# A change to a kernel

A Trainium2 kernel in Tile. Each change is traced through the code before it is run; then its result is given, and at the end why.

## The inputs

From the reference program:

~~~python
D_MODEL = 1024
BATCH = 1
SEQ = 2048
DEPTH = 1
DEC_BATCH = 8
DEC_SEQ = 1
PAST_LEN = 512
PAGE_SIZE = 128
D_MIX = D_MODEL
D_ATT = D_MIX // 2
D_CHK = D_MIX - D_ATT
HEAD_DIM = 64
N_HEADS = D_ATT // HEAD_DIM
CHUNK = 128
CH_GROUP = 128
N_GROUPS = D_CHK // CH_GROUP
Q_BLOCK = 128
EPS = 1e-6
SCALE = HEAD_DIM ** -0.5
SPLIT_IDX = (D_ATT, 2 * D_ATT, 3 * D_ATT, 3 * D_ATT + N_HEADS, 4 * D_ATT + N_HEADS,
             4 * D_ATT + N_HEADS + D_CHK, 4 * D_ATT + N_HEADS + 2 * D_CHK)
D_IN = 4 * D_ATT + N_HEADS + 3 * D_CHK
kernel_name = 'hymba_fox_chunk_gmlp_decode_step'
_drawn_inputs = setup_inputs
def setup_inputs(seed: int = 0) -> dict:
    key = jax.random.key(seed)
    ks = jax.random.split(key, 16)
    f32 = jnp.float32
    n_pages = PAST_LEN // PAGE_SIZE
    n_used = DEC_BATCH * n_pages
    n_phys = n_used + (n_used + 3) // 4
    nrm = jax.random.normal
    x_prompt = nrm(ks[0], (BATCH, SEQ, D_MODEL), f32)
    x_sample = nrm(ks[1], (DEC_BATCH, DEC_SEQ, D_MODEL), f32)
    cache_k = nrm(ks[2], (DEPTH, n_phys, PAGE_SIZE, N_HEADS, HEAD_DIM), f32)
    cache_v = nrm(ks[3], (DEPTH, n_phys, PAGE_SIZE, N_HEADS, HEAD_DIM), f32)
    cache_logf = jax.nn.log_sigmoid(3.0 + nrm(ks[4], (DEPTH, n_phys, PAGE_SIZE, N_HEADS), f32))
    page_table = jax.random.permutation(ks[5], n_phys)[:n_used].reshape(DEC_BATCH, n_pages).astype(jnp.int32)
    g_norm = 1.0 + 0.02 * nrm(ks[6], (DEPTH, D_MODEL), f32)
    w_in = nrm(ks[7], (DEPTH, D_MODEL, D_IN), f32) * D_MODEL ** -0.5
    b_f = 3.0 + 0.5 * nrm(ks[8], (DEPTH, N_HEADS), f32)
    g_q = 1.0 + 0.02 * nrm(ks[9], (DEPTH, HEAD_DIM), f32)
    g_k = 1.0 + 0.02 * nrm(ks[10], (DEPTH, HEAD_DIM), f32)
    g_v = 1.0 + 0.02 * nrm(ks[11], (DEPTH, D_CHK), f32)
    w_s = nrm(ks[12], (DEPTH, N_GROUPS, CHUNK, CHUNK), f32) * CHUNK ** -0.5
    b_s = 1.0 + 0.1 * nrm(ks[13], (DEPTH, N_GROUPS, CHUNK), f32)
    w_out = nrm(ks[14], (DEPTH, D_MIX, D_MODEL), f32) * D_MIX ** -0.5
    return {'x_prompt': x_prompt, 'x_sample': x_sample, 'cache_k': cache_k, 'cache_v': cache_v,
            'cache_logf': cache_logf, 'page_table': page_table, 'g_norm': g_norm, 'w_in': w_in,
            'b_f': b_f, 'g_q': g_q, 'g_k': g_k, 'g_v': g_v, 'w_s': w_s, 'b_s': b_s, 'w_out': w_out}
def setup_inputs(seed=0):
    import zlib
    import numpy as np
    out = dict(_drawn_inputs(seed))
    spreads = {}
    factors = {'cache_logf': 3.08, 'g_norm': 2.721, 'g_q': 25.047, 'g_v': 7.463}
    for name, (base, spread) in spreads.items():
        noise = np.random.default_rng([zlib.crc32(name.encode()), seed]).standard_normal(out[name].shape)
        drawn = base * np.exp(spread * noise) if base else spread * noise
        out[name] = __import__('jax').numpy.asarray(drawn.astype(out[name].dtype))
    for name, factor in factors.items():
        out[name] = (out[name] * factor).astype(out[name].dtype)
    return out
~~~

## The kernel

This version passes the check below. Parts that the changes do not touch are left out, as marked.

~~~python
from contextlib import ExitStack
import concourse.bass as bass
import concourse.tile as tile
from concourse import bass_utils, mybir
from concourse.masks import make_identity
from concourse._compat import with_exitstack
F32 = mybir.dt.float32
F32R = mybir.dt.float32r
BF16 = mybir.dt.bfloat16
I32 = mybir.dt.int32
AF = mybir.ActivationFunctionType
ALU = mybir.AluOpType
AX = mybir.AxisListType
PSUM = bass.MemoryType.PSUM
DRAM = bass.MemoryType.DRAM
P = 128
SEQ = 2048
D = 1024
KT = D // P
NT = SEQ // P
NH = 8
HD = 64
NG = 4
EPS = 1e-6
SCALE = HD ** -0.5
BIG = 1e30
DB = 8
NPG = 4
D_IN = 3592
OQ, OK, OV, OF = 0, 512, 1024, 1536
OZA, OU, OGV, OZC = 1544, 2056, 2568, 3080
NCP = 2
FILL = 0.42
LAG = 4600.0
AVLAG = 3
WK = 10
FGAP = 3000.0
NSC = 3
NTP = 2
NAV = 2
KB0 = (0, 4, 12, 24)
QCS = (0, 1, 2, 3)
POOLSUM = (1, 3)
MLEAD = 1.5
MOFF = 0.2
ACLAG = 4000.0
DEC = 10
@with_exitstack
def hymba_step(ctx, tc, x_prompt, x_sample, cache_k, cache_v, cache_logf, page_table, g_norm, w_in,
               b_f, g_q, g_k, g_v, w_s, b_s, w_out,
               y_prompt, y_sample, k_prompt, v_prompt, logf_prompt,
               k_sample, v_sample, logf_sample, gv_sample):
    nc = tc.nc
# ... lines 54 to 70 left out
    const = ctx.enter_context(tc.tile_pool(name="const", bufs=1))
    big = ctx.enter_context(tc.tile_pool(name="big", bufs=16))
    med = ctx.enter_context(tc.tile_pool(name="med", bufs=11))
    wk = ctx.enter_context(tc.tile_pool(name="wk", bufs=WK))
    sm = ctx.enter_context(tc.tile_pool(name="sm", bufs=12))
    dr = ctx.enter_context(tc.tile_pool(name="dr", bufs=1, space=DRAM))
    cnt = [0]
    def tname(t):
        cnt[0] += 1
        return f"{t}_{cnt[0]}"
    def s8(dt=F32, t="s8"):
        return big.tile([P, 2048], dt, tag="s8", name=tname(t))
    def s4(dt=F32, t="s4"):
        return med.tile([P, D], dt, tag="s4", name=tname(t))
    def raw2():
        return med.tile([P, 512], F32, tag="raw", bufs=3, name=tname("raw"))
    def s2(dt=F32, t="s2"):
        return wk.tile([P, 512], dt, tag="t2", name=tname(t))
    def small(n):
        return sm.tile([P, 8], F32, tag="sm", name=tname("sm"))[:, :n]
    pool_of = {}
    def bank(tag, n=512):
        pool, bufs = pool_of[tag]
        return pool.tile([P, n], F32, tag=tag, bufs=bufs, name=tname(tag))
    class Pe:
        clock = 0.0
        waiting = []
        given = 0
    def pe(ns):
        Pe.clock += ns
    def later(ns, fn):
        Pe.given += 1
        Pe.waiting.append((Pe.clock + ns, Pe.given, fn))
        Pe.waiting.sort(key=lambda w_: w_[:2])
    def pump(all_=False):
        while Pe.waiting and (all_ or Pe.waiting[0][0] <= Pe.clock):
            Pe.waiting.pop(0)[2]()
    def mm(out, lhsT, rhs, start, stop, ns):
        nc.tensor.matmul(out, lhsT, rhs, start=start, stop=stop)
        pe(ns)
    def transpose(out, in_, idn):
        nc.tensor.transpose(out, in_, idn)
        pe(109)
    ctx.enter_context(tc.manual_schedule(engines={mybir.EngineType.PE}))
    ident = const.tile([P, P], F32, name="ident")
    make_identity(nc, ident)
    identb = const.tile([P, P], BF16, name="identb")
# ... lines 118 to 122 left out
    maskb = const.tile([P, 2, P], BF16, name="maskb")
# ... lines 124 to 129 left out
    mhalf = const.tile([P, 8], F32, name="mhalf")
    nc.gpsimd.memset(mhalf, -0.5)
    zero1 = const.tile([P, 1], F32, name="zero1")
    nc.gpsimd.memset(zero1, 0.0)
    pt_sb = const.tile([1, DB * NPG], I32, name="pt_sb")
    nc.gpsimd.dma_start(pt_sb, page_table.rearrange("b n -> (b n)").unsqueeze(0))
    gT = const.tile([P, KT], F32, name="gT")
    nc.scalar.dma_start(gT, g_norm[0].rearrange("(k p) -> p k", p=P), allow_slow_non_contiguous=True)
    gqk = const.tile([P, 2, HD], F32, name="gqk")
# ... lines 139 to 141 left out
    bfb = const.tile([P, NH], F32, name="bfb")
    nc.gpsimd.dma_start(bfb, b_f[0].partition_broadcast(P))
    gvT = const.tile([P, NG], F32, name="gvT")
    nc.gpsimd.dma_start(gvT, g_v[0].rearrange("(g c) -> c g", g=NG), allow_slow_non_contiguous=True)
    bsb = const.tile([P, NG, P], F32, name="bsb")
    nc.gpsimd.dma_start(bsb.rearrange("p g t -> p (g t)"),
                        b_s[0].rearrange("g t -> (g t)").partition_broadcast(P))
    w00 = const.tile([DB, NG], F32, name="w00")
    nc.gpsimd.dma_start(w00, w_s[0][:, 0, 0].partition_broadcast(DB), allow_slow_non_contiguous=True)
    fz_all = const.tile([P, NT, NH], F32, name="fz_all")
    last = const.tile([NH, 4], F32, name="last")
    kbias = const.tile([P, NH, 40], F32, name="kbias")
    qref = const.tile([P, NH, 4], F32, name="qref")
    wst = s4(F32R, "wst").rearrange("s (g t) -> s g t", g=NG)
    hTs = const.tile([P, KT, 40], F32R, name="hTs")
    qk_hi = dr.tile([2 * 512, SEQ], F32, name="qk_hi")
    qk_lo = dr.tile([2 * 512, SEQ], F32, name="qk_lo")
    v_st = dr.tile([SEQ, NH, P], F32, name="v_st")
    mixT = dr.tile([512, SEQ], F32, name="mixT")
    mT = dr.tile([512, SEQ], F32, name="mT")
    zT = dr.tile([512, SEQ], F32, name="zT")
    aT = dr.tile([2, 512, SEQ], F32, name="aT")
    cT = dr.tile([NH, SEQ], F32, name="cT")
    rT = dr.tile([NH, SEQ], F32, name="rT")
    p_s = dr.tile([DB, D_IN], F32, name="p_s")
    q_s = dr.tile([DB, 512], F32, name="q_s")
    ones_d = dr.tile([2, SEQ], F32, name="ones_d")
    mrow = dr.tile([NH, 2, SEQ], F32, name="mrow")
    lastd = dr.tile([NH, 4], F32, name="lastd")
    tiny = dr.tile([3, DB, NH], F32, name="tiny")
    def rstd_of(ss, n, rows, inv_n):
        r = small(n)[:rows]
        nc.gpsimd.tensor_scalar(r, ss, inv_n, EPS, op0=ALU.mult, op1=ALU.add)
        nc.gpsimd.tensor_tensor(r, r, mhalf[:rows, :n], op=ALU.pow)
        return r
    def split(hi, lo, src, eng):
        if eng == "act":
            nc.scalar.copy(hi, src)
        else:
            nc.gpsimd.tensor_scalar(hi, src, 1.0, 0.0, op0=ALU.mult, op1=ALU.add)
        nc.vector.tensor_tensor(lo, src, hi.bitcast(F32), op=ALU.subtract)
    def split_weights(hi, lo, src, g, eng):
        if eng == "act":
            nc.scalar.activation(hi, src, AF.Copy, scale=g)
        else:
            nc.gpsimd.tensor_scalar(hi, src, g, 0.0, op0=ALU.mult, op1=ALU.add)
        nc.vector.scalar_tensor_tensor(lo, src, g, hi.bitcast(F32), op0=ALU.mult, op1=ALU.subtract)
    def log_sigmoid(out, z, rows, n):
# ... lines 190 to 202 left out
        nc.vector.scalar_tensor_tensor(out, z, 0.0, c, op0=ALU.min, op1=ALU.subtract)
    def load_unit(segs, raws=None):
        n = sum(m for _, m in segs)
        out = []
        for k in range(KT):
            if k % 2 == 0:
                hi, lo = (s4(F32R, t)[:, :2 * n].rearrange("p (k f) -> p k f", k=2) for t in ("wh", "wl"))
            raw = (raws[k] if raws else raw2())[:, :n]
            c0 = 0
            for (o, m) in segs:
                nc.sync.dma_start(raw[:, c0:c0 + m], w[k * P:(k + 1) * P, o:o + m])
                c0 += m
            split_weights(hi[:, k % 2], lo[:, k % 2], raw, gT[:, k:k + 1], "pool" if k % 2 else "act")
            out.append((hi[:, k % 2], lo[:, k % 2]))
        return out
    hT = []
    def norm_tile(xa, xv, rows=P):
        nc.sync.dma_start(xv, xa)
        junk = wk.tile([P, D], BF16, tag="t2", name=tname("junk"))[:rows]
        ss = small(1)[:rows]
        nc.scalar.activation(junk, xv, AF.Square, bias=zero1[:rows], accum_out=ss)
        r = rstd_of(ss, 1, rows, 1.0 / D)
        nc.vector.tensor_scalar(xv, xv, r, None, op0=ALU.mult)
        return xv
    xpair = {}
    def norm_prompt(i):
        if i < NT - 2:
            if i % 2 == 0:
                xpair[i // 2] = s8(t="xp")
            xv = xpair[i // 2][:, (i % 2) * D:(i % 2 + 1) * D]
        else:
            xv = s4(t="xt")
        return norm_tile(x[i * P:(i + 1) * P], xv)
# ... lines 236 to 239 left out
        hi, lo = hT[c]
# ... lines 241 to 248 left out
    def turn_sample(hv):
        pt = bank("tp")
        for k in range(KT):
            transpose(pt[:, k * DB:(k + 1) * DB], hv[:, k * P:(k + 1) * P], ident[:DB, :DB])
        p3 = pt[:, :KT * DB].rearrange("p (k t) -> p k t", k=KT)
        nc.vector.memset(hTs.bitcast(F32), 0.0)
        split(hTs[:, :, 0:DB], hTs[:, :, 32:32 + DB], p3, "act")
    def tok_products(unit, n, i):
        hi, lo = hT[i // 2]
        t = slice((i % 2) * P, (i % 2 + 1) * P)
        po = bank("acc")
        for k in range(KT):
            wh, wl = unit[k]
            mm(po[:, :n], hi[:, k, t], wh, k == 0, False, n * 0.422)
            mm(po[:, :n], hi[:, k, t], wl, False, False, n * 0.422)
            mm(po[:, :n], lo[:, k, t], wh, False, k == KT - 1, n * 0.422)
            pump()
        return po
    def sample_products(unit, n, segs):
        po = bank("acc")
        for k in range(KT):
            wh, wl = unit[k]
            mm(po[:40, :n], hTs[:, k], wh, k == 0, False, n * 0.422)
            mm(po[:40, :n], hTs[:, k], wl, False, k == KT - 1, n * 0.422)
            pump()
        t = s2()
        nc.scalar.copy(t[:DB, :n], po[32:32 + DB, :n])
        nc.vector.tensor_tensor(t[:DB, :n], t[:DB, :n], po[:DB, :n], op=ALU.add)
        c0 = 0
        for (o, m) in segs:
            nc.gpsimd.dma_start(p_s[:, o:o + m], t[:DB, c0:c0 + m])
            c0 += m
    def normed(src, n, width, rows=P):
        sq = s2(t="sq")[:rows, :n * width]
        nc.scalar.activation(sq, src, AF.Square, bias=zero1[:rows])
        ss = small(n)[:rows]
        nc.vector.tensor_reduce(ss, sq.rearrange("p (n d) -> p n d", n=n), axis=AX.X, op=ALU.add)
        r = rstd_of(ss, n, rows, 1.0 / width)
        o = s2(t="nrm")[:rows]
        ov = o[:, :n * width].rearrange("p (n d) -> p n d", n=n)
        nc.vector.tensor_tensor(ov, src.rearrange("p (n d) -> p n d", n=n),
                                r.unsqueeze(2).to_broadcast([rows, n, width]), op=ALU.mult)
        return o, ov
    def mul_g(ov, a, b, gap, width, rows=P):
        nc.vector.tensor_tensor(ov[:, a:b], ov[:, a:b], gap.unsqueeze(1).to_broadcast([rows, b - a, width]),
                                op=ALU.mult)
    def qkv_tile(u, unit, i):
        po = tok_products(unit, 392 if u == 3 else 384, i)
        t0 = i * P
        hs = list(range(6 * u, 6 * u + 6))
        nq = len([h for h in hs if h < 8])
        nk = len([h for h in hs if 8 <= h < 16])
        nv = len([h for h in hs if h >= 16])
        m = nq + nk
        if m:
            o, ov = normed(po[:, :m * HD], m, HD)
            if nq:
                mul_g(ov, 0, nq, gqk[:, 0], HD)
            if nk:
                mul_g(ov, nq, m, gqk[:, 1], HD)
                h0 = hs[nq] - 8
                nc.sync.dma_start(k_out[t0:t0 + P, h0 * HD:(h0 + nk) * HD], o[:, nq * HD:m * HD])
            cols = m * HD
            f0 = hs[0] * HD
            def turn():
                pt = bank("tp")
                for j in range(m // 2):
                    transpose(pt[:, j * P:(j + 1) * P], o[:, j * P:(j + 1) * P], ident)
                hi, lo = s2(F32R, "qkh")[:, :cols], s2(F32R, "qkl")[:, :cols]
                split(hi, lo, pt[:, :cols], "act")
                for src, dst in ((hi, qk_hi), (lo, qk_lo)):
                    nc.sync.dma_start(dst[f0:f0 + cols, t0:t0 + P].rearrange("(j p) t -> p j t", p=P),
                                      src.rearrange("p (j t) -> p j t", t=P).bitcast(F32))
            later(LAG, turn)
        if nv:
            c0 = m * HD
            h0 = hs[m] - 16
            vo = s2(t="vo")
            nc.scalar.copy(vo[:, :nv * HD], po[:, c0:c0 + nv * HD])
            nc.sync.dma_start(v_out[t0:t0 + P, h0 * HD:(h0 + nv) * HD], vo[:, :nv * HD])
            for a in range(0, nv, 4):
                b = min(nv, a + 4)
                sv = s2(F32R, "vs")[:, :(b - a) * P].rearrange("p (n e) -> p n e", e=P)
                pv = po[:, c0 + a * HD:c0 + b * HD].rearrange("p (n d) -> p n d", d=HD)
                split(sv[:, :, :HD], sv[:, :, HD:], pv, "act")
                nc.sync.dma_start(v_st[t0:t0 + P, h0 + a:h0 + b], sv.bitcast(F32))
        if u == 3:
            nc.vector.tensor_tensor(fz_all[:, i], po[:, 384:392], bfb, op=ALU.add)
# ... lines 337 to 339 left out
        hi, lo = s2(F32R, "gvh"), s2(F32R, "gvl")
# ... lines 341 to 358 left out
    def feat_steps(po, unit, f0, cp):
        for cc in range(2):
            hi, lo = hT[2 * cp + cc]
            pv = po[:, cc * 256:(cc + 1) * 256]
            for k in range(KT):
                wh, wl = unit[k]
                a, b = wh[:, f0:f0 + P], wl[:, f0:f0 + P]
                mm(pv, a, hi[:, k], k == 0, False, 109)
                mm(pv, a, lo[:, k], False, False, 109)
                mm(pv, b, hi[:, k], False, k == KT - 1, 109)
                yield 327
    def run_steps(g):
        for n, _ in enumerate(g):
            pump()
            if n % DEC == DEC - 1:
                next(dgen, None)
    def twice_silu(po):
        th, sz = s2(t="th"), s2(t="sz")
        nc.scalar.activation(th, po, AF.Tanh, bias=zero1, scale=0.5)
        nc.vector.scalar_tensor_tensor(sz, th, 1.0, po, op0=ALU.add, op1=ALU.mult)
        return sz
    def cols_of(t, f, cp):
        return t[f * P:(f + 1) * P, cp * 512:(cp + 1) * 512]
    def u_steps(unit, f0, f, cp, tag):
        mx = s2(t="mxu")
        nc.sync.dma_start(mx, cols_of(mixT, f, cp))
        po = bank(tag)
        yield from feat_steps(po, unit, f0, cp)
        nc.vector.scalar_tensor_tensor(mx, mx, 0.5, po, op0=ALU.mult, op1=ALU.mult)
        return mx
    def zc_steps(unit, f0, f, cp, tag, mx):
        po = bank(tag)
        yield from feat_steps(po, unit, f0, cp)
        sz = twice_silu(po)
        nc.gpsimd.tensor_tensor(mx, mx, sz, op=ALU.mult)
        nc.sync.dma_start(cols_of(mT, f, cp), mx)
    def za_steps(unit, f0, f, cp, tag):
        po = bank(tag)
        yield from feat_steps(po, unit, f0, cp)
        nc.sync.dma_start(cols_of(zT, f, cp), twice_silu(po))
    def uz_steps(uu, fu, uc, fc, f, cp, tag):
        mx = yield from u_steps(uu, fu, f, cp, tag)
        yield from zc_steps(uc, fc, f, cp, tag, mx)
    def gates():
        css = []
        on = s2(t="on")[:8]
        nc.vector.memset(on, 1.0)
        nc.sync.dma_start(ones_d.rearrange("r (n t) -> (r n) t", n=4), on)
        ones8 = s2(t="ones8")[:NH]
        nc.vector.memset(ones8, 1.0)
        lf = s2(t="lf")[:, :NT * NH]
        log_sigmoid(lf, fz_all.rearrange("p n h -> p (n h)"), P, NT * NH)
        lf3 = lf.rearrange("p (n h) -> p n h", h=NH)
        nc.sync.dma_start(lf_out.rearrange("(n p) h -> p n h", p=P), lf3, allow_slow_non_contiguous=True)
        def turn():
            for b in range(4):
                pt = bank("tp")
                for j in range(4):
                    transpose(pt[:NH, j * P:(j + 1) * P], lf3[:, 4 * b + j], ident)
                lT, cs = s2(t="lT")[:NH], s2(t="cs")[:NH]
                nc.scalar.copy(lT, pt[:NH])
                nc.vector.tensor_tensor_scan(cs, ones8, lT, 0.0 if b == 0 else last[:, b - 1:b],
                                             op0=ALU.mult, op1=ALU.add)
                nc.vector.tensor_copy(last[:, b:b + 1], cs[:, 511:512])
                nc.sync.dma_start(cT[:, b * 512:(b + 1) * 512], cs)
                css.append(cs)
            later(8000, turn_back)
        def turn_back():
            nc.sync.dma_start(lastd, last)
            nc.vector.memset(qref, 0.0)
            nc.sync.dma_start(qref[:, :, 1:4], lastd[:, 0:3].partition_broadcast(P),
                              allow_slow_non_contiguous=True)
            pt = bank("tp")
            for n in range(NT):
                transpose(pt[:, n * NH:(n + 1) * NH], css[n // 4][:, (n % 4) * P:(n % 4 + 1) * P], ident[:NH, :NH])
            cK = pt[:, :NT * NH].rearrange("p (n h) -> p h n", h=NH)
            for c in range(4):
                o, n = KB0[c], 4 * c + 4
                nc.vector.tensor_tensor(kbias[:, :, o:o + n], qref[:, :, c:c + 1].to_broadcast([P, NH, n]),
                                        cK[:, :, :n], op=ALU.subtract)
        later(8000, turn)
    B = DB
    BH = DB * NH
    am_s = dr.tile([B, D], F32, name="am_s")
    z_s = dr.tile([B, 512], F32, name="z_s")
    o_s = dr.tile([B, 512], F32, name="o_s")
    def silu2(z):
        th = s2(t="th")[:B]
        nc.scalar.activation(th, z, AF.Tanh, bias=zero1[:B], scale=0.5)
        nc.vector.scalar_tensor_tensor(th, th, 1.0, z, op0=ALU.add, op1=ALU.mult)
        return th
    def from_ps(o, n=512):
        t = s2(t="ps")[:B, :n]
        nc.sync.dma_start(t, p_s[:, o:o + n])
        return t
    def decode_gate():
        gvn, _ = normed(from_ps(OGV), NG, P, rows=B)
        gvb = s2(t="gvb")[:B]
        nc.sync.dma_start(gvb, g_v[0].partition_broadcast(B))
        nc.vector.tensor_tensor(gvn, gvn, gvb, op=ALU.mult)
        nc.sync.dma_start(gvs_out, gvn)
        m2 = s2(t="m2")[:B]
        m3 = m2.rearrange("p (g c) -> p g c", g=NG)
        nc.vector.tensor_tensor(m3, gvn.rearrange("p (g c) -> p g c", g=NG),
                                w00.unsqueeze(2).to_broadcast([B, NG, P]), op=ALU.mult)
        nc.vector.tensor_tensor(m3, m3, bsb[:B, :, 0:1].to_broadcast([B, NG, P]), op=ALU.add)
        nc.vector.scalar_tensor_tensor(m2, m2, 0.5, from_ps(OU), op0=ALU.mult, op1=ALU.mult)
        nc.vector.tensor_tensor(m2, m2, silu2(from_ps(OZC)), op=ALU.mult)
        nc.sync.dma_start(am_s[:, 512:], m2)
        nc.sync.dma_start(z_s, silu2(from_ps(OZA)))
    def decode_qk():
        nc.sync.dma_start(vs_out, p_s[:, OV:OV + 512])
        qk = []
        for (gi, o) in ((0, OQ), (1, OK)):
            t, ov = normed(from_ps(o), NH, HD, rows=B)
            mul_g(ov, 0, NH, gqk[:B, gi], HD, rows=B)
            qk.append(t)
        qn, kn = qk
        nc.sync.dma_start(ks_out, kn)
        nc.sync.dma_start(q_s, qn)
        t = s2(t="qk")[:B]
        nc.vector.tensor_tensor(t, qn, kn, op=ALU.mult)
        sself = small(NH)[:B]
        nc.vector.tensor_reduce(sself, t.rearrange("p (n d) -> p n d", n=NH), axis=AX.X, op=ALU.add)
        nc.sync.dma_start(tiny[1], sself)
        fz2 = from_ps(OF, NH)
        nc.vector.tensor_tensor(fz2, fz2, bfb[:B], op=ALU.add)
        lf2 = s2(t="lf2")[:B, :NH]
        log_sigmoid(lf2, fz2, B, NH)
        nc.sync.dma_start(lfs_out, lf2)
        nc.sync.dma_start(tiny[0], lf2)
    dmas = [None, None]
    def page_loads(b, g, jobs):
        prev = dmas.pop(0)
        at = pt_sb[0:1, b * NPG + g:b * NPG + g + 1]
        with (tc.issue_after(prev.ins) if prev is not None else ExitStack()):
            reg = nc.sync.value_load(at, min_val=0, max_val=n_phys - 1)
        for src, dst in jobs:
            ins = nc.sync.dma_start(dst, src[bass.ds(reg, 1)].rearrange("o p f -> (o p) f"))
        dmas.append(ins)
    def decode_attention():
# ... lines 500 to 516 left out
        pt = bank("tp")
# ... lines 518 to 521 left out
        pt = bank("tp")
# ... lines 523 to 542 left out
        pt = bank("tp")
# ... lines 544 to 546 left out
        onef, oner = keep[:, 768:776], const.tile([P, 8], F32R, name="oner")
# ... lines 548 to 566 left out
            def summed(b=b, hi=hi, lo=lo):
                po = bank("tp")
                mm(po[:8], oner, hi, True, False, 216)
                mm(po[:8], oner, lo, False, True, 216)
                t = s2(t="ob")[:1]
                nc.scalar.copy(t, po[:1])
                nc.sync.dma_start(o_s[b:b + 1], t)
# ... lines 574 to 589 left out
    def out_sample(am):
        pt = bank("tp")
        for k in range(KT):
            transpose(pt[:, k * B:(k + 1) * B], am[:, k * P:(k + 1) * P], ident[:B, :B])
        p3 = pt[:, :KT * B].rearrange("p (k t) -> p k t", k=KT)
        amT = s2(F32R, "amTs")[:, :KT * 40].rearrange("p (k t) -> p k t", k=KT)
        nc.vector.memset(amT.bitcast(F32), 0.0)
        split(amT[:, :, 0:B], amT[:, :, 32:32 + B], p3, "act")
        xys = s4(t="xys")[:B]
        nc.sync.dma_start(xys, xs)
        yield
        for f in range(2):
            po = bank("acc")
            for k in range(KT):
                wh, wl = (t[:, f * 512:(f + 1) * 512] for t in wo_hl[k])
                mm(po[:40], amT[:, k], wh, k == 0, False, 216)
                mm(po[:40], amT[:, k], wl, False, k == KT - 1, 216)
            t = s2(t="so")[:B]
            nc.scalar.copy(t, po[32:32 + B])
            nc.vector.tensor_tensor(t, t, po[:B], op=ALU.add)
            xf = xys[:, f * 512:(f + 1) * 512]
            nc.vector.tensor_tensor(xf, t, xf, op=ALU.add)
        nc.sync.dma_start(ys, xys)
    SEGS = [[(0, 384)], [(384, 384)], [(768, 384)], [(1152, 392)],
            [(OGV, 512)], [(OU, 256), (OZC, 256)], [(OU + 256, 256), (OZC + 256, 256)], [(OZA, 512)]]
    WID = [sum(m for _, m in s) for s in SEGS]
    order = [3, 0, 1, 2, 4, 5, 6, 7]
    dgen = decode_attention()
    with ExitStack() as p1:
        psa = p1.enter_context(tc.tile_pool(name="psa", bufs=2, space=PSUM, reuse_waits="tile"))
        pool_of.update(acc=(psa, 4), tp=(psa, 2), pm=(psa, 2))
        normd = {0: norm_prompt(0)}
        raws = [s8(t="wraw") for _ in range(2)]
        units = {order[0]: load_unit(SEGS[order[0]], [raws[k // 4][:, (k % 4) * 512:(k % 4 + 1) * 512]
                                                      for k in range(KT)])}
# ... lines 625 to 627 left out
        nc.gpsimd.dma_start(wsr3, w_s[0].rearrange("g t s -> t g s"))
        nc.gpsimd.affine_select(wsr3, wsr3, pattern=[[0, NG], [-1, P]], compare_op=ALU.is_ge, fill=0.0,
                                base=0, channel_multiplier=1)
        def mix_weights():
            wsp = bank("tp")
            for g in range(NG):
                transpose(wsp[:, g * P:(g + 1) * P], wsr[:, g * P:(g + 1) * P], ident)
            wsp3 = wsp.rearrange("s (g t) -> s g t", g=NG)
            split(wst[:, :, :P], wst[:, :, P:], wsp3, "act")
        for pos, u in enumerate(order):
            unit = units.pop(u)
            nxt = order[pos + 1] if pos + 1 < len(order) else None
            if u <= 4:
                for i in range(NT):
                    if pos == 0:
                        if i == 0:
                            turn_tile(0, normd.pop(0))
                        if i + 2 < NT:
                            normd[i + 2] = norm_prompt(i + 2)
                        elif i + 2 == NT:
                            normd["s"] = norm_tile(xs, s4(t="xt")[:DB], DB)
                        if i + 1 < NT:
                            turn_tile(i + 1, normd.pop(i + 1))
                        else:
                            turn_sample(normd.pop("s"))
                        if i == 3:
                            mix_weights()
                    if u <= 3:
                        qkv_tile(u, unit, i)
                    else:
                        gv_tile(unit, i)
                    if i == (NT - 1 if pos == 0 else 7) and nxt is not None:
                        units[nxt] = load_unit(SEGS[nxt])
                sample_products(unit, WID[u], SEGS[u])
                if u == 3:
                    gates()
                if u == 2:
                    decode_qk()
            else:
                sample_products(unit, WID[u], SEGS[u])
                for cp in range(NCP):
                    if u < 7:
                        for f in range(2):
                            run_steps(uz_steps(unit, f * P, unit, 256 + f * P, 2 * (u - 5) + f, cp, "acc"))
                    else:
                        for f in range(4):
                            run_steps(za_steps(unit, f * P, f, cp, "acc"))
                    if u == 7 and cp == 0:
                        decode_gate()
                    if cp == 1 and nxt is not None:
                        units[nxt] = load_unit(SEGS[nxt])
        pump(all_=True)
    p2 = ctx.enter_context(ExitStack())
    psb = p2.enter_context(tc.tile_pool(name="psb", bufs=1, space=PSUM, reuse_waits="tile"))
    pool_of.update(sc=(psb, NSC), tp=(psb, NTP), av=(psb, NAV), fl=(psb, 1))
    def fill_weights(o):
        hi, lo = (s4(F32R, t).rearrange("p (k f) -> p k f", k=KT) for t in ("fh", "fl"))
        for half in range(2):
            raw = raw2().rearrange("p (k f) -> p k f", k=4)
            nc.sync.dma_start(raw, w[half * 512:(half + 1) * 512, o:o + P].rearrange("(k p) f -> p k f", p=P))
            for k in range(4):
                kk = 4 * half + k
                nc.gpsimd.tensor_scalar(raw[:, k], raw[:, k], gT[:, kk:kk + 1], 0.0, op0=ALU.mult, op1=ALU.add)
            sl = slice(4 * half, 4 * half + 4)
            nc.gpsimd.tensor_scalar(hi[:, sl], raw, 1.0, 0.0, op0=ALU.mult, op1=ALU.add)
            nc.gpsimd.tensor_tensor(lo[:, sl], raw, hi[:, sl].bitcast(F32), op=ALU.subtract)
        return [(hi[:, k], lo[:, k]) for k in range(KT)]
    def filler():
        jobs = [(o + f * P, f) for f in range(4) for o in (OZA, OU, OZC)] if NCP < 4 else []
        nxt = fill_weights(jobs[0][0]) if jobs else None
        mxs = {}
        for n, (o, f) in enumerate(jobs):
            unit = nxt
            if n + 1 < len(jobs):
                nxt = fill_weights(jobs[n + 1][0])
            for cp in range(NCP, 4):
                if n % 3 == 0:
                    yield from za_steps(unit, 0, f, cp, "fl")
                elif n % 3 == 1:
                    mxs[cp] = yield from u_steps(unit, 0, f, cp, "fl")
                else:
                    yield from zc_steps(unit, 0, f, cp, "fl", mxs.pop(cp))
                yield 0
    fgen = filler()
    debt, hold = [0.0], [0.0]
    def fill(ns):
        debt[0] += ns
        while debt[0] > 0 and Pe.clock >= hold[0]:
            got = next(fgen, None)
            if got is None:
                return
            if got == 0:
                hold[0] = Pe.clock + FGAP
            debt[0] -= got
    def load_head(h):
        k1, nb, k2, vst = s8(F32R, "k1"), s8(t="nb"), s8(F32R, "k2"), s8(F32R, "vst")
        b = 512 + h * HD
        nc.sync.dma_start(k1[:HD].bitcast(F32), qk_hi[b:b + HD])
        nc.sync.dma_start(k1[HD:].bitcast(F32), qk_lo[b:b + HD])
        q1 = load_hi(h, 0)
        nc.sync.dma_start(nb, cT[h].partition_broadcast(P))
        nc.sync.dma_start(k2[:HD].bitcast(F32), qk_hi[b:b + HD])
        nc.sync.dma_start(k2[HD:HD + 2].bitcast(F32), ones_d)
        v3 = vst.rearrange("p (n e) -> p n e", e=P)
        nc.sync.dma_start(v3.bitcast(F32), v_st[:, h].rearrange("(n p) e -> p n e", p=P))
        return dict(h=h, k1=k1, k2=k2, nb=nb, vst=v3, q1=q1)
    def pieces(nk):
        n = (nk + 511) // 512
        if nk % n == 0 and (nk // n) % 2 == 0 and nk // n >= 256:
            return [(a * (nk // n), nk // n) for a in range(n)]
        return [(a * 512, min(512, nk - a * 512)) for a in range(n)]
    def load_queries(h, c):
        t = s4(F32R, "q2")
        a, cs = h * HD, slice(c * 512, (c + 1) * 512)
        nc.sync.dma_start(t[:HD, :512].bitcast(F32), qk_hi[a:a + HD, cs])
        nc.sync.dma_start(t[HD:, :512].bitcast(F32), qk_hi[a:a + HD, cs])
        nc.sync.dma_start(t[:HD, 512:].bitcast(F32), qk_lo[a:a + HD, cs])
        nc.sync.dma_start(t[HD:HD + 2, 512:].bitcast(F32), mrow[h, :, cs])
        return t
    def load_hi(h, c):
        t = s4(F32R, "q1")
        a, cs = h * HD, slice(c * 1024, (c + 1) * 1024)
        nc.sync.dma_start(t[:HD].bitcast(F32), qk_hi[a:a + HD, cs])
        nc.sync.dma_start(t[HD:].bitcast(F32), qk_hi[a:a + HD, cs])
        return t
    def maxima(hd):
        h = hd["h"]
        mn = sm.tile([P, NT], F32, tag="mn", bufs=2, name=tname("mn"))
        for c in range(2):
            q = hd["q1"]
            if c == 0:
                hd["q1"] = load_hi(h, 1)
            for i in range(8 * c, 8 * c + 8):
                part = small(4)
                cut = pieces((i + 1) * P)
                for n, (c0, m) in enumerate(cut):
                    sp = bank("tp")[:, :m]
                    end = n == len(cut) - 1
                    mm(sp, q[:, (i % 8) * P:(i % 8 + 1) * P], hd["k1"][:, c0:c0 + m], True, not end, max(m, 256) * 0.422)
                    if end:
                        mm(sp[:, m - P:], identb, maskb[:, 0], False, True, 56)
                    nc.vector.tensor_tensor_reduce(out=sp, in0=sp, in1=hd["nb"][:, c0:c0 + m], scale=1.0,
                                                   scalar=(3.0e38 if n == 0 else part[:, n - 1:n]),
                                                   op0=ALU.add, op1=ALU.min,
                                                   accum_out=mn[:, i:i + 1] if end else part[:, n:n + 1])
                    yield m * 0.422
        md = sm.tile([P, NT], F32, tag="md", bufs=2, name=tname("md"))
        mx = sm.tile([P, 2, NT], F32R, tag="mx", bufs=2, name=tname("mx"))
        nc.gpsimd.tensor_tensor(md.rearrange("p (c n) -> p c n", c=4), qref[:, h].unsqueeze(2).to_broadcast([P, 4, 4]),
                                mn.rearrange("p (c n) -> p c n", c=4), op=ALU.subtract)
        nc.gpsimd.tensor_scalar(mx[:, 0], md, 1.0, 0.0, op0=ALU.mult, op1=ALU.add)
        nc.gpsimd.tensor_tensor(mx[:, 1], md, mx[:, 0].bitcast(F32), op=ALU.subtract)
        def turn():
            pt = bank("tp")
            transpose(pt[:2 * NT, :P], mx.rearrange("p r n -> p (r n)").bitcast(F32), ident)
            t = s2(t="mt")[:2 * NT, :P]
            nc.scalar.copy(t, pt[:2 * NT, :P])
            nc.sync.dma_start(mrow[h].rearrange("r (n p) -> (r n) p", p=P), t)
        later(2500, turn)
    avq = []
    def run_av(keep):
        while len(avq) > keep:
            avq.pop(0)()
    due = {}
    def flush(slot, fn=None):
        if slot in due and fn in (None, due[slot]):
            due.pop(slot)()
    def values(hd):
        h = hd["h"]
        pump(all_=True)
        rs = sm.tile([P, NT], F32, tag="rs", bufs=2, name=tname("rs"))
        nxt = load_queries(h, QCS[0])
        for at, c in enumerate(QCS):
            q = nxt
            if at < 3:
                nxt = load_queries(h, QCS[at + 1])
            acc = aux[:, (at % 2) * 512:(at % 2 + 1) * 512]
            st = {}
            for kt in range(4 * c + 4):
                n0 = max(0, kt - 4 * c) * P
                ns = max(512 - n0, 256) * 0.422
                sp = bank("sc")
                ks = slice(kt * P, (kt + 1) * P)
                mm(sp[:, n0:], hd["k1"][:, ks], q[:, n0:512], True, False, ns)
                if kt >= 4 * c:
                    mm(sp[:, n0:n0 + P], identb, maskb[:, 1], False, False, 56)
                mm(sp[:, n0:], hd["k2"][:HD + 2, ks], q[:HD + 2, 512 + n0:], False, True, ns)
                if kt == 0:
                    flush(at % 2)
                p = acc if kt == 0 else s2(t="p")
                nc.scalar.activation(p[:, n0:], sp[:, n0:], AF.Exp, bias=kbias[:, h, KB0[c] + kt:KB0[c] + kt + 1], scale=-1.0)
                hi, lo = s2(F32R, "ph"), s2(F32R, "pl")
                split(hi[:, n0:], lo[:, n0:], p[:, n0:], "act")
                if kt > 0:
                    (nc.gpsimd if c in POOLSUM else nc.vector).tensor_tensor(acc[:, n0:], acc[:, n0:], p[:, n0:], op=ALU.add)
                def step(kt=kt, hi=hi, lo=lo, n0=n0, ns=ns, acc=acc, c=c, st=st, at=at):
                    if kt == 0:
                        st["av"] = bank("av")
                    av, fin = st["av"], kt == 4 * c + 3
                    mm(av[:, n0:], hd["vst"][:, kt], hi[:, n0:], kt == 0, False, ns)
                    mm(av[:, n0:], hd["vst"][:, kt], lo[:, n0:], False, fin, ns)
                    if fin:
                        t = s2(t="at")
                        nc.scalar.copy(t, av)
                        for e in range(2):
                            o = h * HD
                            nc.sync.dma_start(aT[e, o:o + HD, c * 512:(c + 1) * 512], t[e * HD:(e + 1) * HD])
                        def add_up():
                            pt = bank("tp")
                            for j in range(4):
                                transpose(pt[:, j * P:(j + 1) * P], acc[:, j * P:(j + 1) * P], ident)
                            nc.vector.tensor_reduce(rs[:, 4 * c:4 * c + 4], pt.rearrange("p (j k) -> p j k", j=4),
                                                    axis=AX.X, op=ALU.add)
                        due[at % 2] = add_up
                        later(ACLAG, lambda: flush(at % 2, add_up))
                avq.append(step)
                c0 = Pe.clock
                run_av(AVLAG)
                yield 2 * ns + Pe.clock - c0
        def done():
            nc.vector.reciprocal(rs, rs)
            pt = bank("tp")
            transpose(pt[:NT, :P], rs, ident)
            t = s2(t="rt")[:NT, :P]
            nc.scalar.copy(t, pt[:NT, :P])
            nc.sync.dma_start(rT[h].rearrange("(n p) -> n p", p=P), t)
        avq.append(lambda: later(ACLAG + 3000, done))
    MT = 17408 * 0.422
    VT = 17408 * 0.422 * 4
    def merge(vg, mg, ratio):
        vdone = mdone = 0.0
        while vg or mg:
            if mg and (not vg or mdone / MT <= (vdone / VT - MOFF) * MLEAD):
                c = next(mg, None)
                if c is None:
                    mg = None
                    continue
                mdone += c
            else:
                c = next(vg, None)
                if c is None:
                    vg = None
                    continue
                vdone += c
            fill(c * ratio)
            pump()
    heads = {0: load_head(0)}
    aux = s8(t="aux")
    for _ in dgen:
        pass
    merge(None, maxima(heads[0]), 2.0)
    for h in range(NH):
        hd = heads.pop(h)
        if h + 1 < NH:
            heads[h + 1] = load_head(h + 1)
        merge(values(hd), maxima(heads[h + 1]) if h + 1 < NH else None, FILL)
    run_av(0)
    pump(all_=True)
    hold[0] = 0.0
    while next(fgen, None) is not None:
        pass
    p2.close()
    psc = ctx.enter_context(tc.tile_pool(name="psc", bufs=1, space=PSUM, reuse_waits="tile"))
    pool_of.update(acc=(psc, 5), tp=(psc, 3))
    wo_hl = []
    for k in range(KT):
        if k < 7:
            t = s8(F32R, "wo")
            hi, lo = t[:, :D], t[:, D:]
        else:
            hi, lo = s4(F32R, "woh"), s4(F32R, "wol")
        for b in range(2):
            raw = raw2()
            nc.sync.dma_start(raw, wo[k * P:(k + 1) * P, b * 512:(b + 1) * 512])
            split(hi[:, b * 512:(b + 1) * 512], lo[:, b * 512:(b + 1) * 512], raw, "pool" if b else "act")
        wo_hl.append((hi, lo))
    def rows_of(t, t0):
        return t[:, t0:t0 + P].rearrange("(k p) t -> p k t", p=P)
    def out_tile(i):
        t0 = i * P
        az = s4(t="az")
        a4, z4 = (az[:, b * 512:(b + 1) * 512].rearrange("p (k t) -> p k t", k=4) for b in range(2))
        m4, r4, b4 = (s2(t=t).rearrange("p (k t) -> p k t", k=4) for t in ("m4", "r4", "b4"))
        nc.sync.dma_start(a4, rows_of(aT[0], t0))
        nc.sync.dma_start(b4, rows_of(aT[1], t0))
        nc.sync.dma_start(z4, rows_of(zT, t0))
        nc.sync.dma_start(m4, rows_of(mT, t0))
        rv = rT[:, t0:t0 + P].rearrange("(k o) t -> o k t", o=2)
        for o in range(2):
            nc.sync.dma_start(r4[o * HD:(o + 1) * HD], rv[o].partition_broadcast(HD))
        xy = s4(t="xy")
        nc.sync.dma_start(xy, x[t0:t0 + P])
        nc.gpsimd.tensor_tensor(a4, a4, b4, op=ALU.add)
        nc.gpsimd.tensor_tensor(z4, z4, r4, op=ALU.mult)
        nc.vector.scalar_tensor_tensor(a4, a4, 0.5, z4, op0=ALU.mult, op1=ALU.mult)
        hi, lo = (s4(F32R, t).rearrange("p (k t) -> p k t", k=KT) for t in ("amh", "aml"))
        split(hi[:, 4:], lo[:, 4:], m4, "act")
        split(hi[:, :4], lo[:, :4], a4, "act")
        for f in range(2):
            fs = slice(f * 512, (f + 1) * 512)
            po = bank("acc")
            for n, k in enumerate((4, 5, 6, 7, 0, 1, 2, 3)):
                wh, wl = wo_hl[k]
                mm(po, hi[:, k], wh[:, fs], n == 0, False, 216)
                mm(po, hi[:, k], wl[:, fs], False, False, 216)
                mm(po, lo[:, k], wh[:, fs], False, n == KT - 1, 216)
                yield 648
            nc.vector.tensor_tensor(xy[:, fs], xy[:, fs], po, op=ALU.add)
        nc.sync.dma_start(y[t0:t0 + P], xy)
    outs = [out_tile(i) for i in range(NT)]
    am = decode_out()
    for i, g in enumerate(outs):
        for _ in g:
            pump()
        if i == 12:
            gs = out_sample(am)
            next(gs)
        if i == 13:
            next(gs, None)
_INS = ['x_prompt', 'x_sample', 'cache_k', 'cache_v', 'cache_logf', 'page_table', 'g_norm', 'w_in',
        'b_f', 'g_q', 'g_k', 'g_v', 'w_s', 'b_s', 'w_out']
_OUTS = [((1, 2048, 1024), 'float32'), ((8, 1, 1024), 'float32'), ((1, 1, 2048, 8, 64), 'float32'),
         ((1, 1, 2048, 8, 64), 'float32'), ((1, 1, 2048, 8), 'float32'), ((1, 8, 1, 8, 64), 'float32'),
         ((1, 8, 1, 8, 64), 'float32'), ((1, 8, 1, 8), 'float32'), ((1, 8, 1, 4, 128), 'float32')]
def kernel(**inputs):
# ... lines 953 to 959 left out
    for name in _INS:
        a = _np.ascontiguousarray(inputs[name])
        arrays[f"in_{name}_dram"] = a
        args.append(nc.dram_tensor(f"in_{name}_dram", a.shape, _mybir.dt.from_np(a.dtype), kind="ExternalInput").ap())
    for i, (shape, dtype) in enumerate(_OUTS):
        dt = _mybir.dt.from_np(_np.dtype(dtype))
        args.append(nc.dram_tensor(f"out_{i}_dram", shape, dt, kind="ExternalOutput").ap())
# ... lines 967 to 971 left out
~~~

## The check

Each version is built for the chip and then run in the instruction-level simulator with its race detector on. The run must end, and the outputs must be finite and agree with the reference within bounds. A version can fail by a data race, a semaphore race, a deadlock, NaN or inf, wrong values, a read of memory that it has not written, or a refusal by the build. The simulator fills memory that was never written with NaN and refuses most reads of bytes that still belong to an earlier tile. Tile gives a tile its slot at its first write; tiles of one tag take their slots in the order in which the code first writes them, while other ready work may be reordered; a deadlock over slots is found when the kernel is built.

## Change 1, to the kernel above

~~~diff
--- before.py
+++ after.py
@@ -33,6 +33,7 @@
 FILL = 0.42
 LAG = 4600.0
 AVLAG = 3
+NPAIR = 5
 WK = 10
 FGAP = 3000.0
 NSC = 3
@@ -40,11 +41,12 @@
 NAV = 2
 KB0 = (0, 4, 12, 24)
 QCS = (0, 1, 2, 3)
-POOLSUM = (1, 3)
-MLEAD = 1.5
-MOFF = 0.2
+POOLSUM = (0, 1, 2, 3)
+AHEAD = 0.6
+QLEAD = 4
+PRE = 2.0
 ACLAG = 4000.0
-DEC = 10
+DEC = 6
 @with_exitstack
 def hymba_step(ctx, tc, x_prompt, x_sample, cache_k, cache_v, cache_logf, page_table, g_norm, w_in,
                b_f, g_q, g_k, g_v, w_s, b_s, w_out,
@@ -652,6 +654,8 @@
                             turn_sample(normd.pop("s"))
                         if i == 3:
                             mix_weights()
+                    if u == 4 and i == 4:
+                        decode_qk()
                     if u <= 3:
                         qkv_tile(u, unit, i)
                     else:
@@ -661,8 +665,6 @@
                 sample_products(unit, WID[u], SEGS[u])
                 if u == 3:
                     gates()
-                if u == 2:
-                    decode_qk()
             else:
                 sample_products(unit, WID[u], SEGS[u])
                 for cp in range(NCP):
@@ -676,6 +678,8 @@
                         decode_gate()
                     if cp == 1 and nxt is not None:
                         units[nxt] = load_unit(SEGS[nxt])
+        for _ in dgen:
+            pass
         pump(all_=True)
     p2 = ctx.enter_context(ExitStack())
     psb = p2.enter_context(tc.tile_pool(name="psb", bufs=1, space=PSUM, reuse_waits="tile"))
@@ -719,24 +723,31 @@
             if got == 0:
                 hold[0] = Pe.clock + FGAP
             debt[0] -= got
-    def load_head(h):
-        k1, nb, k2, vst = s8(F32R, "k1"), s8(t="nb"), s8(F32R, "k2"), s8(F32R, "vst")
+    def load_keys(h):
+        k1, nb = s8(F32R, "k1"), s8(t="nb")
         b = 512 + h * HD
         nc.sync.dma_start(k1[:HD].bitcast(F32), qk_hi[b:b + HD])
         nc.sync.dma_start(k1[HD:].bitcast(F32), qk_lo[b:b + HD])
-        q1 = load_hi(h, 0)
         nc.sync.dma_start(nb, cT[h].partition_broadcast(P))
+        return dict(h=h, k1=k1, nb=nb)
+    def load_values(hd):
+        k2, vst = s8(F32R, "k2"), s8(F32R, "vst")
+        h = hd["h"]
+        b = 512 + h * HD
         nc.sync.dma_start(k2[:HD].bitcast(F32), qk_hi[b:b + HD])
         nc.sync.dma_start(k2[HD:HD + 2].bitcast(F32), ones_d)
         v3 = vst.rearrange("p (n e) -> p n e", e=P)
         nc.sync.dma_start(v3.bitcast(F32), v_st[:, h].rearrange("(n p) e -> p n e", p=P))
-        return dict(h=h, k1=k1, k2=k2, nb=nb, vst=v3, q1=q1)
+        hd.update(k2=k2, vst=v3)
     def pieces(nk):
         n = (nk + 511) // 512
         if nk % n == 0 and (nk // n) % 2 == 0 and nk // n >= 256:
             return [(a * (nk // n), nk // n) for a in range(n)]
         return [(a * 512, min(512, nk - a * 512)) for a in range(n)]
     def load_queries(h, c):
+        while (h, c) not in shifted:
+            if next(mgen, None) is None:
+                pump(all_=True)
         t = s4(F32R, "q2")
         a, cs = h * HD, slice(c * 512, (c + 1) * 512)
         nc.sync.dma_start(t[:HD, :512].bitcast(F32), qk_hi[a:a + HD, cs])
@@ -753,10 +764,11 @@
     def maxima(hd):
         h = hd["h"]
         mn = sm.tile([P, NT], F32, tag="mn", bufs=2, name=tname("mn"))
+        nxt = load_hi(h, 0)
         for c in range(2):
-            q = hd["q1"]
+            q = nxt
             if c == 0:
-                hd["q1"] = load_hi(h, 1)
+                nxt = load_hi(h, 1)
             for i in range(8 * c, 8 * c + 8):
                 part = small(4)
                 cut = pieces((i + 1) * P)
@@ -771,39 +783,47 @@
                                                    op0=ALU.add, op1=ALU.min,
                                                    accum_out=mn[:, i:i + 1] if end else part[:, n:n + 1])
                     yield m * 0.422
-        md = sm.tile([P, NT], F32, tag="md", bufs=2, name=tname("md"))
-        mx = sm.tile([P, 2, NT], F32R, tag="mx", bufs=2, name=tname("mx"))
-        nc.gpsimd.tensor_tensor(md.rearrange("p (c n) -> p c n", c=4), qref[:, h].unsqueeze(2).to_broadcast([P, 4, 4]),
-                                mn.rearrange("p (c n) -> p c n", c=4), op=ALU.subtract)
-        nc.gpsimd.tensor_scalar(mx[:, 0], md, 1.0, 0.0, op0=ALU.mult, op1=ALU.add)
-        nc.gpsimd.tensor_tensor(mx[:, 1], md, mx[:, 0].bitcast(F32), op=ALU.subtract)
+                if i % 4 == 3:
+                    shifts(h, i // 4, mn)
+    shifted = set()
+    def shifts(h, c, mn):
+        mx = sm.tile([P, 2, 4], F32R, tag="mx", bufs=2, name=tname("mx"))
+        m4 = mn[:, 4 * c:4 * c + 4]
+        md = small(4)
+        nc.vector.tensor_scalar(md, m4, -1.0, qref[:, h, c:c + 1], op0=ALU.mult, op1=ALU.add)
+        nc.vector.tensor_copy(mx[:, 0], md)
+        nc.vector.tensor_tensor(mx[:, 1], md, mx[:, 0].bitcast(F32), op=ALU.subtract)
         def turn():
+            shifted.add((h, c))
             pt = bank("tp")
-            transpose(pt[:2 * NT, :P], mx.rearrange("p r n -> p (r n)").bitcast(F32), ident)
-            t = s2(t="mt")[:2 * NT, :P]
-            nc.scalar.copy(t, pt[:2 * NT, :P])
-            nc.sync.dma_start(mrow[h].rearrange("r (n p) -> (r n) p", p=P), t)
-        later(2500, turn)
+            transpose(pt[:8, :P], mx.rearrange("p r n -> p (r n)").bitcast(F32), ident)
+            t = s2(t="mt")[:8, :P]
+            nc.scalar.copy(t, pt[:8, :P])
+            for r in range(2):
+                nc.sync.dma_start(mrow[h, r, c * 512:(c + 1) * 512].rearrange("(n p) -> n p", p=P), t[4 * r:4 * r + 4])
+        later(1500, turn)
     avq = []
     def run_av(keep):
         while len(avq) > keep:
             avq.pop(0)()
     due = {}
+    nt = [0]
+    qload = {}
     def flush(slot, fn=None):
         if slot in due and fn in (None, due[slot]):
             due.pop(slot)()
     def values(hd):
         h = hd["h"]
-        pump(all_=True)
         rs = sm.tile([P, NT], F32, tag="rs", bufs=2, name=tname("rs"))
-        nxt = load_queries(h, QCS[0])
         for at, c in enumerate(QCS):
-            q = nxt
-            if at < 3:
-                nxt = load_queries(h, QCS[at + 1])
-            acc = aux[:, (at % 2) * 512:(at % 2 + 1) * 512]
+            q = qload.pop((h, c))
+            acc = accs[at % 2]
             st = {}
             for kt in range(4 * c + 4):
+                if kt == 4 * c + 4 - QLEAD:
+                    to = (h, QCS[at + 1]) if at < 3 else (h + 1, QCS[0])
+                    if to[0] < NH:
+                        qload[to] = load_queries(*to)
                 n0 = max(0, kt - 4 * c) * P
                 ns = max(512 - n0, 256) * 0.422
                 sp = bank("sc")
@@ -816,7 +836,9 @@
                     flush(at % 2)
                 p = acc if kt == 0 else s2(t="p")
                 nc.scalar.activation(p[:, n0:], sp[:, n0:], AF.Exp, bias=kbias[:, h, KB0[c] + kt:KB0[c] + kt + 1], scale=-1.0)
-                hi, lo = s2(F32R, "ph"), s2(F32R, "pl")
+                pair = ring[nt[0] % NPAIR]
+                nt[0] += 1
+                hi, lo = pair[:, :512], pair[:, 512:]
                 split(hi[:, n0:], lo[:, n0:], p[:, n0:], "act")
                 if kt > 0:
                     (nc.gpsimd if c in POOLSUM else nc.vector).tensor_tensor(acc[:, n0:], acc[:, n0:], p[:, n0:], op=ALU.add)
@@ -854,33 +876,41 @@
         avq.append(lambda: later(ACLAG + 3000, done))
     MT = 17408 * 0.422
     VT = 17408 * 0.422 * 4
-    def merge(vg, mg, ratio):
-        vdone = mdone = 0.0
-        while vg or mg:
-            if mg and (not vg or mdone / MT <= (vdone / VT - MOFF) * MLEAD):
-                c = next(mg, None)
-                if c is None:
-                    mg = None
-                    continue
-                mdone += c
-            else:
-                c = next(vg, None)
-                if c is None:
-                    vg = None
-                    continue
-                vdone += c
-            fill(c * ratio)
+    heads = {}
+    def all_maxima():
+        for h in range(NH):
+            yield from maxima(heads[h])
+            if h + 1 < NH:
+                load_values(heads[h + 1])
+    mgen = all_maxima()
+    heads[0] = load_keys(0)
+    load_values(heads[0])
+    aux = s8(F32R, "aux")
+    ring = [aux[:, :D], aux[:, D:]] + [s4(F32R, "pair") for _ in range(NPAIR - 2)]
+    accs = [s2(t="acc") for _ in range(2)]
+    mdone = 0.0
+    while mdone < AHEAD * MT:
+        c = next(mgen)
+        mdone += c
+        fill(c * PRE)
+        pump()
+    qload[0, QCS[0]] = load_queries(0, QCS[0])
+    for h in range(NH):
+        if h + 1 < NH:
+            heads[h + 1] = load_keys(h + 1)
+        vdone = 0.0
+        for c in values(heads[h]):
+            vdone += c
+            fill(c * FILL)
             pump()
-    heads = {0: load_head(0)}
-    aux = s8(t="aux")
-    for _ in dgen:
-        pass
-    merge(None, maxima(heads[0]), 2.0)
-    for h in range(NH):
-        hd = heads.pop(h)
-        if h + 1 < NH:
-            heads[h + 1] = load_head(h + 1)
-        merge(values(hd), maxima(heads[h + 1]) if h + 1 < NH else None, FILL)
+            while mdone / MT < min(h + vdone / VT + AHEAD, NH):
+                m = next(mgen, None)
+                if m is None:
+                    mdone = NH * MT
+                    break
+                mdone += m
+                fill(m * FILL)
+                pump()
     run_av(0)
     pump(all_=True)
     hold[0] = 0.0
~~~

### Trace

1. The hunks, in order.
- Constants: `NPAIR = 5`, `POOLSUM` all four chunks, `AHEAD`, `QLEAD = 4`, `PRE`, `DEC = 6`.
- `decode_qk()` moves from the end of u = 2 to u = 4, i = 4; it touches `p_s`, `q_s`, `tiny`, tag `t2`.
- The drain of `dgen` moves inside `p1`, so its `bank("tp")` comes from `psa`.
- `load_head` splits into `load_keys` (`k1`, `nb`) and `load_values` (`k2`, `vst`), tag `s8`.
- `load_queries` drives `mgen` until `(h, c) in shifted`.
- `maxima` loads its own `q1` (tag `s4`); `shifts` writes `mrow[h, r, chunk c]` per four tiles (tags `mx`, `sm`, `tp`, `t2`).
- `values` loses `pump(all_=True)`, prefetches through `qload`, takes `acc` from `accs` and `hi, lo` from `ring`.
- `merge` becomes one `mgen`; `aux` is F32R, with three `s4` "pair" tiles and two `s2` "acc" tiles held to the end.

2. Is `p_s` written before `decode_qk` reads it? It reads columns 0..1543, written by `sample_products` of u = 3, 0, 1, 2, all before u = 4 in `order`. `dgen` first advances in `run_steps`, at u = 5, after `q_s` and `tiny` are written.

3. `DEC = 6`: `uz_steps` yields 32 times, 5 advances, 8 runs, 40; `za_steps` yields 16 times, 2 advances, 8 runs, 16. The old count was 24 + 8 = 32. The drain follows `decode_gate()`, but more steps now come before it. Most of `decode_attention` is left out, so what those steps read cannot be checked.

4. `shifts` arithmetic: `md = m4 * -1 + qref[:, h, c]`, the old `qref - mn`. The pointer scalar is [128, 1] fp32 in SBUF from partition 0, legal for VectorE. `mx` flattened is (r n), 8 columns; after the transpose rows 0..3 are hi and 4..7 lo, and `t[4 * r:4 * r + 4]` fills `mrow[h, r, c*512:(c+1)*512]` as 4 × 128. `tensor_copy(mx[:, 0], md)` writes F32R as the removed GpSimd op did, and the lo term absorbs any rounding. `mn` columns 4c..4c+3 are written by `accum_out` before the call at `i % 4 == 3`.

5. Is `mrow` written before `load_queries` reads it? `shifted.add` and the two DMAs sit in one `turn`, which completes its tracing before the `while` exits. Every `load_queries` passes that loop, so the removed `pump(all_=True)` is covered. `qref` and `kbias` come from `turn_back`, pumped in phase 1.

6. How does `turn` get pumped inside that loop? `next(mgen, None)` calls no `pump`; `pump(all_=True)` runs only once `mgen` is exhausted. If the loop is entered with the key missing and `mgen` alive, it runs `mgen` through every head, and a later entry of `heads` may not exist yet. So the pacing decides.

7. Prologue: per tile i `maxima` yields (i+1)·128 columns; the sum to i is 64(i+1)(i+2), total 17408. The target 0.6 × 17408 = 10445 lies after i = 11 (9984), inside i = 12, whose pieces are four of 416: two pieces give 10816. Shifts c = 0, 1, 2 were called. The clock since shift 1 (after i = 7) far exceeds 1500, so (0,0) and (0,1) are in `shifted` at the first two loads.

8. Steady state. A `values` step yields `2 * ns` plus one AV step of `2 * ns`, with `ns` floored at 256 columns, so a head sums to 40 steps: diagonals 512+384+256+256 = 1408 per chunk, total 4·1408 + 24·512 = 17920 against 17408, ratio 1.03. Prefetch points: (h,1) at c = 0, kt = 0; (h,2) at c = 1, kt = 4; (h,3) at c = 2, kt = 8; (h+1,0) at c = 3, kt = 12.
- (h,2): shift called at 0.574 of the head, before h + 0.6; by then about 3456/17408 = 0.2·VT ≈ 5800 ns have passed with a pump each step. Present.
- (h,3): needs `mgen` past the end of head h, at fraction 0.4. At c = 2, kt = 8 progress is (1408 + 3456 + 4096)/17408 = 0.51. The shift is called on the `next` after the last yield, near 0.4 to 0.43; the remaining 0.08·29385 ≈ 2400 ns plus maxima and filler time exceeds 1500. For h = 0 the first three steps lack AV time, about 0.035 less in fraction; the shift is placed by `vdone` and the load by the step, so the gap shrinks by as much, but with the maxima and filler time it still exceeds 1500.
- (h+1,0): progress (1408+3456+5504+6144)/17408 = 0.95, `mgen` at h+1.55, well past 1280/17408.
- h = 7: `mgen` ends at `mdone` = 8·MT or by None; if the last `next` never fires through rounding, `load_queries(7,3)` calls it, gets None, and pumps all. Present either way.

9. Are `heads` entries there in time? `mgen` enters head h+1 at fraction 0.4 of `values(h)`, after `load_keys(h + 1)`. The maximum target is h + 1.63, short of head h+2. `load_values(heads[h+1])` runs at that same point, before `values(h+1)`. At the next head's start `mdone` is slightly ahead and idles.

10. Ring reuse. Pair n is written by `split` in step n and rewritten at n+5. After `run_av(AVLAG)` in step n, steps up to n−3 have been traced, so the reader of pair n is traced at n+3, before n+5. The `done` lambda in `avq` takes a place and only makes the pops earlier. Tile orders the rewrite after the matmul reads. Reads cover `[:, n0:]` only, the columns just written.

11. `accs` reuse. `add_up` for chunk at is registered when its last step runs, three steps into the next chunk; `flush(at % 2)` at kt = 0 two chunks on precedes the Exp that rewrites `acc`. The shortest intervening chunk has 4 steps, and across heads slot 1's last step pops within chunk 0. `rs` is complete before `done`: `done` is due at ACLAG + 3000 after `add_up`'s ACLAG, and `later` sorts by time. With `pump(all_)` gone, `rs` has bufs = 2 and `done` fires 7000 ns after its lambda is popped in the third step of a head of over 30000 ns. GpSimd's add uses SBUF operands only.

12. Slot pressure. `s8` (16): `hT` holds 8 pairs in left-out lines, possibly all still live for the filler's cp = 2, 3, which is chunks 4..7, 8 tiles at one tile each for hi and lo. Old peak: two heads' 8 less released, plus `aux`. New peak: `k1`, `k2`, `vst` of h, four of h+1, `aux`: 8, since `nb` of h ends before `load_values(h+1)`. Total 16, which fits. `s4` (11): pairs 3, filler 4, `q2` 2, `q1` 2 = 11; `wst` is last used in u = 4. This is exactly full. The next `fill_weights` waits for the previous unit's release, already traced; `load_hi(h+1, 1)` waits on a `q1` whose readers precede it. A third `q2` never coexists. `t2` (10): 2 `accs`, 2 `mxs`, `th`, `sz`, `p`, `at`, `mt`, `rt`, and no `ph`/`pl`, lower than before. `mx` bufs 2: each is released 1500 ns later, with shifts further apart. Whether `decode_attention` keeps an `s4` tile (`keep`) alive for `decode_out` is left out.

13. Phase 3 needs 7 `s8` and `s4` tiles after `ring` and `accs` have their last use; they are released by then.

14. Weighing: no certain fault appears in the printed lines. The riskiest items are the `s4` tag at exactly 11 of 11, a build deadlock if a left-out tile persists, and the pump-free loop in `load_queries`, closed by the pacing in step 8. The riskiest new access is the ring rewrite, closed by `run_av(AVLAG)` with 3 < `NPAIR`. The forecast is a pass.

Verdict before the run: it passes the check (chance of passing: 62 in 100).

### Result

The version passed the check.

## Why change 1 passed

A near version deadlocked:

~~~text
DeadlockException: Deadlock detected!
Tile raw_1358_8368 (needed by I-8369, InstDMACopy from kernel.py::691) is waiting for a slot of tag 'raw' of pool 'med' (bufs=3); all of that tag's slots are held by raw_1236_7796, raw_1237_7804, raw_1357_8360.
Tile aux_1126_7363 (needed by I-7622, InstTensorCopy from kernel.py::181) is waiting for a slot of tag 's8' of pool 'big' (bufs=16); all of that tag's slots are held by hh_103_649, hh_124_770, hh_145_891, hh_167_1013, hl_104_650, hl_125_771, hl_146_892, hl_168_1014, k1_1121_7350, k1_1195_7598, k2_1123_7352, k2_1197_7600, nb_1122_7351, nb_1196_7599, vst_1124_7353, vst_1198_7601.
[cut]
~~~

From that version to this one:

~~~diff
--- before.py
+++ after.py
@@ -724,16 +724,20 @@
                 hold[0] = Pe.clock + FGAP
             debt[0] -= got
-    def load_head(h):
-        k1, nb, k2, vst = s8(F32R, "k1"), s8(t="nb"), s8(F32R, "k2"), s8(F32R, "vst")
+    def load_keys(h):
+        k1, nb = s8(F32R, "k1"), s8(t="nb")
         b = 512 + h * HD
         nc.sync.dma_start(k1[:HD].bitcast(F32), qk_hi[b:b + HD])
         nc.sync.dma_start(k1[HD:].bitcast(F32), qk_lo[b:b + HD])
-        q1 = load_hi(h, 0)
         nc.sync.dma_start(nb, cT[h].partition_broadcast(P))
+        return dict(h=h, k1=k1, nb=nb)
+    def load_values(hd):
+        k2, vst = s8(F32R, "k2"), s8(F32R, "vst")
+        h = hd["h"]
+        b = 512 + h * HD
         nc.sync.dma_start(k2[:HD].bitcast(F32), qk_hi[b:b + HD])
         nc.sync.dma_start(k2[HD:HD + 2].bitcast(F32), ones_d)
         v3 = vst.rearrange("p (n e) -> p n e", e=P)
         nc.sync.dma_start(v3.bitcast(F32), v_st[:, h].rearrange("(n p) e -> p n e", p=P))
-        return dict(h=h, k1=k1, k2=k2, nb=nb, vst=v3, q1=q1)
+        hd.update(k2=k2, vst=v3)
     def pieces(nk):
         n = (nk + 511) // 512
@@ -761,8 +765,9 @@
         h = hd["h"]
         mn = sm.tile([P, NT], F32, tag="mn", bufs=2, name=tname("mn"))
+        nxt = load_hi(h, 0)
         for c in range(2):
-            q = hd["q1"]
+            q = nxt
             if c == 0:
-                hd["q1"] = load_hi(h, 1)
+                nxt = load_hi(h, 1)
             for i in range(8 * c, 8 * c + 8):
                 part = small(4)
@@ -876,6 +881,9 @@
         for h in range(NH):
             yield from maxima(heads[h])
+            if h + 1 < NH:
+                load_values(heads[h + 1])
     mgen = all_maxima()
-    heads[0] = load_head(0)
+    heads[0] = load_keys(0)
+    load_values(heads[0])
     aux = s8(F32R, "aux")
     ring = [aux[:, :D], aux[:, D:]] + [s4(F32R, "pair") for _ in range(NPAIR - 2)]
@@ -890,5 +898,5 @@
     for h in range(NH):
         if h + 1 < NH:
-            heads[h + 1] = load_head(h + 1)
+            heads[h + 1] = load_keys(h + 1)
         vdone = 0.0
         for c in values(heads[h]):
~~~

The place that decides is tag `s8`, `bufs=16`. The deciding rule comes from the check's statement and the message: a tile takes its slot at its first write, in code order within a tag, so `aux` queues behind every `s8` load traced before its first `split` in `values`.

In the near version `load_head(h + 1)` wrote four tiles there. The prologue stops at `AHEAD * MT`, so head 0's `nb` was still live. The message lists 4 `hh`, 4 `hl` and two each of `k1`, `k2`, `nb`, `vst`: 16, with `aux_1126_7363` as the seventeenth. The cycle is likely this: the AV matmuls need `aux`, and the `maxima` and filler matmuls that would free a slot stand behind them under `tc.manual_schedule`. The Trainium skill, "TensorE: Matmul & The Clock Gate", states that matmuls keep program order. The `raw` wait is likely a consequence.

Here `load_keys` takes two slots: 8 + 4 + 2 = 14, and `aux` makes 15. `load_values(heads[h + 1])` follows `yield from maxima(heads[h])`, after the last reader of `nb`: 15 − 1 + 2 = 16. The repair also moves `load_hi(h, 0)` into `maxima`; that is tag `s4`, which the printed part of the message does not name. The original kernel's `load_head` was protected by `merge(None, maxima(heads[0]), 2.0)`, which finished with `nb` first. The chip: not run.

The trace in hindsight. Step 12 decided it: the `s8` peak of 16, with `nb` of head h ending before `load_values(h+1)`. Its eight live `hT` tiles rested on left-out lines; the message's `hh` and `hl` names confirm them. Step 14 ranked `s4`, the pump-free loop and the ring as riskiest and omitted `s8`, equally full, where the near version broke.

Step 8 has a false number, "about 0.035 less in fraction": the three AV steps still queued at c = 2, kt = 8 are 512 wide, 3·2·512/(4·17408) = 0.044. In later heads the same three steps are missing, but the head before leaves three AV steps of 384, 256 and 256 columns, which add 2·896/(4·17408) = 0.026; by `vdone` the step's 0.51 is there nearer 0.50, and its 0.95 nearer 0.93. The conclusion stands.

Steps 3 and 12 left `decode_attention` open. The pass settles, in the simulator, the earlier decode steps, the `s4` count and the pacing of `load_queries`.

To carry over. When a change moves a prefetch or keeps a tile alive longer in a pool tag that is nearly full, count the live tiles at each first write in code order, including a tile declared early but written late. Check that the reader which frees the needed slot does not stand behind the waiting tile's consumer in the fixed matmul order.
